# A change to a kernel

A Trainium2 kernel in Tile for eight cores. Each change is traced through the code before it is run; then its result is given, and at the end why.

## The inputs

From the reference program:

~~~python
D_MODEL = 1024
BATCH = 1
SEQ = 2048
DEPTH = 1
MIX_WIDTH = D_MODEL
SB_WIDTH = D_MODEL // 2
SB_HEADS = 8
SB_HEAD_DIM = SB_WIDTH // SB_HEADS
POOL_WIDTH = MIX_WIDTH - SB_WIDTH
POOL_WINDOWS = (2, 4, 8, 16)
POOL_GROUPS = len(POOL_WINDOWS)
POOL_GROUP_DIM = POOL_WIDTH // POOL_GROUPS
IN_WIDTH = 3 * SB_WIDTH + POOL_WIDTH
D_FF = -(-8 * D_MODEL // (3 * 256)) * 256
Q_BLOCK = 128
N_MOD = 6
EPS = 1e-6
kernel_name = "hybrid_stickbreak_pool_block"
_drawn_inputs = setup_float32
def setup_float32(seed: int = 0) -> dict:
    key = jax.random.key(0)
    ks = jax.random.split(key, 16)
    f32 = jnp.float32
    def nrm(k, shape, fan_in):
        return jax.random.normal(k, shape, f32) * fan_in ** -0.5
    def gain(k):
        return 1.0 + 0.05 * jax.random.normal(k, (DEPTH, D_MODEL), f32)
    return {
        "x": jax.random.normal(ks[0], (BATCH, SEQ, D_MODEL), f32),
        "c": jax.random.normal(ks[1], (BATCH, D_MODEL), f32),
        "w_cond": nrm(ks[2], (DEPTH, D_MODEL, N_MOD * D_MODEL), D_MODEL),
        "b_cond": 0.01 * jax.random.normal(ks[3], (DEPTH, N_MOD * D_MODEL), f32),
        "g_mix_pre": gain(ks[4]),
        "g_mix_post": gain(ks[5]),
        "w_in": nrm(ks[6], (DEPTH, D_MODEL, IN_WIDTH), D_MODEL),
        "w_pool": nrm(ks[7], (DEPTH, POOL_GROUPS, POOL_GROUP_DIM, POOL_GROUP_DIM), POOL_GROUP_DIM),
        "pool_scale": 1.0 + 0.1 * jax.random.normal(ks[8], (DEPTH, POOL_WIDTH), f32),
        "w_out": nrm(ks[9], (DEPTH, MIX_WIDTH, D_MODEL), MIX_WIDTH),
        "g_ffn_pre": gain(ks[10]),
        "g_ffn_post": gain(ks[11]),
        "w_gate": nrm(ks[12], (DEPTH, D_MODEL, D_FF), D_MODEL),
        "w_up": nrm(ks[13], (DEPTH, D_MODEL, D_FF), D_MODEL),
        "w_down": nrm(ks[14], (DEPTH, D_FF, D_MODEL), D_FF),
    }
def setup_float32(seed=0):
    import zlib
    import numpy as np
    out = dict(_drawn_inputs(seed))
    spreads = {}
    factors = {'b_cond': 3.724}
    for name, (base, spread) in spreads.items():
        noise = np.random.default_rng([zlib.crc32(name.encode()), seed]).standard_normal(out[name].shape)
        drawn = base * np.exp(spread * noise) if base else spread * noise
        out[name] = __import__('jax').numpy.asarray(drawn.astype(out[name].dtype))
    for name, factor in factors.items():
        out[name] = (out[name] * factor).astype(out[name].dtype)
    return out
def setup_inputs():
    return {k: jnp.asarray(v).astype(jnp.bfloat16) for k, v in setup_float32(0).items()}
~~~

## The kernel

This version passes the check below.

~~~python
import numpy as np
import ml_dtypes
from concourse import mybir
import concourse.bass as bass
from concourse.masks import make_identity
from concourse.libnrt import PhysicalAddress, get_dma_mask_from_physical, logical_to_physical_core_id
A = mybir.AluOpType
F = mybir.ActivationFunctionType
AX = mybir.AxisListType
BF = mybir.dt.bfloat16
F32 = mybir.dt.float32
EPS = 1e-6
WINS = (2, 4, 8, 16)
NFF = 22
NKT = 8
def input_shard_spec():
    eight = ("core_a", "core_b", "hbm")
    return {"w_cond": (None, eight, None), "c": (None, eight)}
def _bands():
    main = np.zeros((8, 2, 128, 4, 128), np.float32)
    halo = np.zeros((8, 3, 128, 4, 128), np.float32)
    j = np.arange(128)
    for r in range(8):
        for c in range(2):
            t = c * 1024 + r * 128 + j
            for g, win in enumerate(WINS):
                cnt = np.minimum(t + 1, win).astype(np.float32)
                for i in range(128):
                    main[r, c, i, g] = np.where((i <= j) & (i > j - win), 1.0 / cnt, 0.0) - (i == j)
                for p in range(16):
                    row = np.where(p - 16 > j - win, 1.0 / cnt, 0.0)
                    if r > 0:
                        halo[r, c, (r - 1) * 16 + p, g] = row
                    elif c == 1:
                        halo[r, 2, 7 * 16 + p, g] = row
    t = np.concatenate([main, halo], axis=1).transpose(0, 2, 1, 3, 4).reshape(1024, 5 * 512)
    return np.ascontiguousarray(t.astype(ml_dtypes.bfloat16))
def kernel(tc, ins, outs):
    with tc.manual_schedule(engines={mybir.EngineType.PE, mybir.EngineType.Activation, mybir.EngineType.DVE, mybir.EngineType.Pool, mybir.EngineType.SP}):
        _body(tc, ins, outs)
def _body(tc, ins, outs):
    nc = tc.nc
    G = [list(range(8))]
    out = outs[0]
    x = ins["x"]
    w_in = ins["w_in"]
    bands_d = nc.inline_tensor(_bands(), name="bands")
    A2A = dict(rearrange="R p S f -> S p R f")
    AG = dict(repeat="R p f -> S p R f")
    HAL = dict(repeat="R p c f -> S (R p) c f")
    def coll(dsts, srcs, pats):
        with tc.collective(replica_groups=G, shared_outs=dsts, sems=1) as cc:
            yield
            n = 0
            for d, src, pat in zip(dsts, srcs, pats):
                n += cc.remote_dma_broadcast_einops(d, src, remote_sem=cc.sems[0], **pat)
            cc.wait_inc(cc.sems[0], n, acquire=dsts)
        yield
    with tc.sbuf_pool(name="sb", bufs=1) as sb, tc.psum_pool(name="ps", bufs=1) as ps:
        def pd():
            return ps.tile([128, 512], F32, name="d", bufs=2)
        def pg():
            return ps.tile([128, 512], F32, name="g", bufs=2)
        def pz():
            return ps.tile([128, 512], F32, name="z", bufs=2)
        def pt():
            return ps.tile([128, 512], BF, name="t", bufs=1)
        def pat():
            return ps.tile([128, 512], BF, name="avb", tag="av", bufs=1)
        def pa():
            return ps.tile([128, 512], F32, name="av", tag="av", bufs=1)
        regA = sb.tile([128, 22528], BF, name="regA")
        win_t = regA[:, 0:16384].rearrange("p (k f) -> p k f", k=8)
        wc_t = regA[:, 16384:22528]
        wup = regA[:].rearrange("p (k f) -> p k f", k=8)
        wgate_t = sb.tile([128, 22528], BF, name="wgate")
        wgate = wgate_t[:].rearrange("p (k f) -> p k f", k=8)
        wout = sb.tile([128, 8, 1024], BF, name="wout")
        wpool = sb.tile([128, 4, 128], BF, name="wpool")
        xs = sb.tile([128, 2, 1024], BF, name="xs")
        band = sb.tile([128, 5, 4, 128], BF, name="band", tag="bx", bufs=1)
        ident = sb.tile([128, 128], BF, name="ident")
        onesb = sb.tile([128, 128], BF, name="onesb")
        onesf = sb.tile([128, 1], F32, name="onesf")
        nhalf = sb.tile([128, 1], F32, name="nhalf")
        maskb = sb.tile([128, 128], BF, name="maskb")
        ccol = sb.tile([128, 1], BF, name="ccol")
        vrow = sb.tile([128, 128], BF, name="vrow")
        vcol = sb.tile([128, 128], F32, name="vcol")
        rcv = [sb.tile([128, 8, 192], BF, name=f"rcv{c}") for c in range(2)]
        kk = sb.tile([128, 2048], BF, name="kk")
        us = sb.tile([128, 2, 512], BF, name="us")
        hal = sb.tile([128, 2, 512], BF, name="hal")
        jk = sb.tile([128, 512], BF, name="jk")
        mods = sb.tile([128, 48], F32, name="mods")
        acol = sb.tile([128, 2, 8], F32, name="acol")
        sc = sb.tile([128, 1], BF, name="sc")
        sg0 = sb.tile([128, 1], F32, name="sg0")
        nc.vector.memset(nhalf[:], -0.5)
        nc.scalar.activation(sg0[:], nhalf[:], F.Sigmoid)
        nc.vector.memset(onesb[:], 1.0)
        nc.vector.memset(onesf[:], 1.0)
        nc.vector.memset(vrow[:], 0.0)
        nc.vector.memset(us[:, 0], 0.0)
        make_identity(nc, ident[:])
        wrm = pd()
        def warm(n):
            for _ in range(n):
                nc.tensor.matmul(wrm[:], lhsT=onesb[:], rhs=us[:, 0], start=True, stop=True)
        warm(10)
        nc.sync.dma_start(out=ccol[:], in_=ins["c"][0, :].rearrange("(p o) -> p o", o=1))
        nc.sync.dma_start(out=wc_t[:, 0:1024], in_=ins["w_cond"][0, :, 0:1024])
        nc.sync.dma_start(out=wc_t[:, 1024:2048], in_=ins["w_cond"][0, :, 1024:2048])
        pid = nc.sync.partition_id()
        nc.sync.dma_start(out=xs[:, 0], in_=x[0, bass.ds(pid * 128, 128), :])
        nc.scalar.dma_start(out=vrow[0:48, :], in_=ins["b_cond"][0, :].rearrange("(r f) -> r f", f=128))
        for i, n in enumerate(("g_mix_pre", "g_mix_post", "g_ffn_pre", "g_ffn_post")):
            nc.scalar.dma_start(out=vrow[48 + 8 * i:56 + 8 * i, :], in_=ins[n][0, :].rearrange("(r f) -> r f", f=128))
        nc.scalar.dma_start(out=vrow[80:84, :], in_=ins["pool_scale"][0, :].rearrange("(r f) -> r f", f=128))
        def load_win(k):
            nc.sync.dma_start(out=win_t[:, k, 0:1536], in_=w_in[0, k * 128:(k + 1) * 128, 0:1536])
        load_win(0)
        def ms_tile():
            return sb.tile([128, 1], F32, name="ms", bufs=4)
        def rstd_a(ms):
            t = sb.tile([128, 1], F32, name="rt", bufs=2)
            if len(ms) == 1:
                nc.vector.tensor_scalar(t[:], ms[0], EPS, None, A.add)
            else:
                nc.vector.tensor_scalar(t[:], ms[0], ms[1], EPS, A.add, A.add)
            return t
        def rstd_b(t):
            r = sb.tile([128, 1], F32, name="rr", bufs=2)
            nc.gpsimd.tensor_tensor(r[:], t[:], nhalf[:], A.pow)
            return r
        def transp8(src_bf, alt=False):
            tps = [pt(), ps.tile([128, 512], BF, name="db", tag="d", bufs=2) if alt else pat()]
            for k in range(8):
                nc.tensor.transpose(tps[k // 4][:, (k % 4) * 128:(k % 4 + 1) * 128], src_bf[:, k * 128:(k + 1) * 128], ident[:])
            return tps
        def evac_mod(tps, a, sh):
            hT = sb.tile([128, 8, 128], BF, name="hT", bufs=2)
            for k in range(4):
                nc.scalar.activation(hT[:, k], tps[0][:, k * 128:(k + 1) * 128], F.Identity, bias=sh[:, k:k + 1], scale=a[:, k:k + 1])
                j = k + 4
                nc.vector.tensor_scalar(hT[:, j], tps[1][:, k * 128:(k + 1) * 128], a[:, j:j + 1], sh[:, j:j + 1], A.mult, A.add)
            return hT
        nc.scalar.activation(sg0[:], ccol[:], F.Sigmoid)
        nc.vector.tensor_tensor(sc[:], ccol[:], sg0[:], A.mult)
        def mod_mm(lo, hi, tile):
            for j in range(lo, hi):
                nc.tensor.matmul(tile[:, j - lo:j - lo + 1], lhsT=wc_t[:, j * 128:(j + 1) * 128], rhs=sc[:], start=True, stop=True)
        def mod_fin(lo, hi, mg):
            nc.vector.tensor_reduce(mods[:, lo:hi], mg[:].rearrange("p r f -> p f r"), AX.X, A.add)
            nc.vector.tensor_tensor(mods[:, lo:hi], mods[:, lo:hi], vcol[:, lo:hi], A.add)
        pm = pa()
        mod_mm(0, 16, pm)
        warm(4)
        msa = sb.tile([128, 16], F32, name="msa")
        mga = sb.tile([128, 8, 16], F32, name="mga")
        nc.vector.tensor_copy(msa[:], pm[:, 0:16])
        nc.vector.tensor_copy(win_t[:, 1, 0:1], msa[:, 0:1])
        load_win(1)
        nc.sync.dma_start(out=xs[:, 1], in_=x[0, bass.ds(pid * 128 + 1024, 128), :])
        for k in range(2, 8):
            load_win(k)
        def load_u(k):
            nc.sync.dma_start(out=win_t[:, k, 1536:2048], in_=w_in[0, k * 128:(k + 1) * 128, 1536:2048])
        for k in range(4):
            load_u(k)
        xns = []
        def x_chain(c):
            ms = [ms_tile(), ms_tile()]
            for h in range(2):
                nc.scalar.activation(jk[:], xs[:, c, h * 512:(h + 1) * 512], F.Square, scale=1.0 / 32, accum_out=ms[h][:])
            r = rstd_b(rstd_a([ms[0][:], ms[1][:]]))
            xn = sb.tile([128, 1024], BF, name="xn", bufs=1)
            nc.vector.tensor_scalar(xn[:], xs[:, c], r[:], None, A.mult)
            xns.append(xn)
        g0 = coll([mga[:]], [msa[:]], [AG])
        next(g0)
        next(g0)
        x_chain(0)
        for _ in g0:
            pass
        e1src = [[None], [None]]
        e1 = [coll([rcv[c][:]], e1src[c], [A2A]) for c in range(2)]
        next(e1[0])
        vtb = ps.tile([128, 512], BF, name="vtb", tag="g", bufs=2)
        nc.tensor.transpose(vtb[:, 0:128], vrow[:], ident[:])
        nc.vector.tensor_copy(vcol[:], vtb[:, 0:128])
        tp0 = transp8(xns[0])
        warm(3)
        mod_fin(0, 16, mga)
        nc.vector.scalar_tensor_tensor(acol[:, 0], mods[:, 8:16], 1.0, vcol[:, 48:56], A.add, A.mult)
        hT0 = evac_mod(tp0, acol[:, 0], mods[:, 0:8])
        x_chain(1)
        nc.gpsimd.memset(maskb[:], 0.0)
        nc.gpsimd.affine_select(maskb[:], maskb[:], [[-1, 128]], A.is_gt, -1e30, base=0, channel_multiplier=1)
        nc.gpsimd.memset(kk[64:128, :], 0.0)
        NM = 3
        mbuf = [sb.tile([128, 513], F32, name=f"m{i}") for i in range(NM)]
        pbuf = [sb.tile([128, 513], F32, name=f"P{i}") for i in range(4)]
        for i in range(NM):
            nc.vector.memset(mbuf[i][:, 512:513], 1.0)
        def proj_units(c, hT, mk):
            qp, kp = mk(), mk()
            vp = pg()
            for k in range(8):
                for h in range(8):
                    t = (qp, kp)[h // 4]
                    nc.tensor.matmul(t[:, (h % 4) * 128:(h % 4 + 1) * 128], lhsT=win_t[:, k, h * 128:(h + 1) * 128],
                                     rhs=hT[:, k], start=(k == 0 and h % 4 == 0), stop=(k == 7), skip_group_check=True)
                nc.tensor.matmul(vp[:], lhsT=hT[:, k], rhs=win_t[:, k, 1024:1536], start=(k == 0), stop=(k == 7))
                yield
            snd = sb.tile([128, 2048], BF, name="snd", tag="scr", bufs=1)[:, 0:1536].rearrange("p (h f) -> p h f", h=8)
            sv = snd.rearrange("p (a b) f -> p b a f", b=2)
            for b in range(2):
                nc.scalar.copy(sv[0:64, b, :, 0:128], qp[64 * b:64 * b + 64, :].rearrange("p (a t) -> p a t", a=4))
                nc.vector.tensor_copy(sv[64:128, b, :, 0:128], kp[64 * b:64 * b + 64, :].rearrange("p (a t) -> p a t", a=4))
            nc.scalar.copy(snd[:, :, 128:192], vp[:].rearrange("p (h f) -> p h f", h=8))
            if c == 0:
                nc.vector.memset(wc_t[:, 2048:2049], 0.0)
            e1src[c][0] = snd
            for _ in e1[c]:
                pass
            yield
        def copy_k(c):
            nc.vector.tensor_copy(kk[0:64, c * 1024:(c + 1) * 1024].rearrange("p (r t) -> p r t", r=8), rcv[c][64:128, :, 0:128])
        def u_units(hTs):
            for c in range(2):
                up = pg()
                for k in range(8):
                    nc.tensor.matmul(up[:], lhsT=hTs[c][:, k], rhs=win_t[:, k, 1536:2048], start=(k == 0), stop=(k == 7))
                    if k % 2 == 1:
                        yield
                nc.scalar.copy(us[:, c], up[:])
            yield
        gg = []
        msb = sb.tile([128, 32], F32, name="msb")
        mgb = sb.tile([128, 8, 32], F32, name="mgb")
        xb = coll([mgb[:], hal[:]], [msb[:], us[112:128, :, :]], [AG, HAL])
        def mods_b1():
            pm = pg()
            mod_mm(16, 48, pm)
            nc.vector.tensor_copy(msb[:], pm[:, 0:32])
        def mods_b2():
            mod_fin(16, 48, mgb)
            nc.vector.scalar_tensor_tensor(acol[:, 1], mods[:, 32:40], 1.0, vcol[:, 64:72], A.add, A.mult)
            gcs = []
            for i, (mo, go) in enumerate(((16, 56), (40, 72))):
                gc = sb.tile([128, 8], BF, name=f"gc{i}")
                nc.vector.tensor_tensor(gc[:], mods[:, mo:mo + 8], vcol[:, go:go + 8], A.mult)
                gcs.append(gc)
            yield
            for i in range(2):
                if i == 1:
                    yield "gg0"
                g = sb.tile([128, 1024], BF, name=f"gg{i}")
                for h in range(2):
                    gp = pd()
                    for j in range(4):
                        k = h * 4 + j
                        nc.tensor.matmul(gp[:, j * 128:(j + 1) * 128], lhsT=gcs[i][:, k:k + 1].to_broadcast([128, 128]), rhs=ident[:], start=True, stop=True, skip_group_check=True)
                    nc.scalar.copy(g[:, h * 512:(h + 1) * 512], gp[:])
                gg.append(g)
                yield
        pieces = []
        for tb in range(16):
            L = (tb + 1) * 128
            top = (L - 1) // 512
            for j in range(top, -1, -1):
                lo, hi = j * 512, min(j * 512 + 512, L)
                pieces.append(dict(tb=tb, lo=lo, n=hi - lo, diag=hi == L, first=j == top, last=j == 0))
        NC0 = sum(p["tb"] < 8 for p in pieces)
        NP = len(pieces)
        avt = {}
        def att_z(q):
            p = pieces[q]
            tb, lo, n = p["tb"], p["lo"], p["n"]
            z = pd() if q < 4 else pz()
            nc.tensor.matmul(z[:, 0:n], lhsT=rcv[tb // 8][:, tb % 8, 0:128], rhs=kk[:, lo:lo + n], start=True, stop=not p["diag"], skip_group_check=True)
            if p["diag"]:
                nc.tensor.matmul(z[:, n - 128:n], lhsT=ident[:], rhs=maskb[:], start=False, stop=True, skip_group_check=True)
            nc.scalar.activation(mbuf[q % NM][:, 512 - n:512], z[:, 0:n], F.Sigmoid, scale=-0.125)
        def att_scan(q):
            p = pieces[q]
            n = p["n"]
            m = mbuf[q % NM]
            P = pbuf[q % 4]
            o = 512 - n
            nc.vector.tensor_tensor_scan(P[:, o:513][:, ::-1], m[:, o:513][:, ::-1], onesf[:].to_broadcast([128, n + 1]),
                                         1.0 if p["first"] else pieces[q - 1]["carry"], A.mult, A.mult)
            p["carry"] = P[:, o:o + 1]
        def att_sub(q):
            p = pieces[q]
            n = p["n"]
            P = pbuf[q % 4]
            o = 512 - n
            p["w"] = w = sb.tile([128, 512], BF, name="w", bufs=5)
            eng = nc.gpsimd
            eng.tensor_tensor(w[:, 0:n], P[:, o + 1:513], P[:, o:512], A.subtract)
        def att_T(q):
            p = pieces[q]
            n = p["n"]
            tp = pt()
            for b in range(n // 128):
                nc.tensor.transpose(tp[:, b * 128:(b + 1) * 128], p["w"][:, b * 128:(b + 1) * 128], ident[:])
            p["wT"] = wT = sb.tile([128, 512], BF, name="wT", bufs=3)
            nc.scalar.copy(wT[:, 0:n], tp[:, 0:n])
        def att_av(q):
            p = pieces[q]
            tb, lo, n = p["tb"], p["lo"], p["n"]
            c, i = tb // 8, tb % 8
            if c not in avt:
                avt[c] = pa()
            for b in range(n // 128):
                sblk = lo // 128 + b
                nc.tensor.matmul(avt[c][:, i * 64:(i + 1) * 64], lhsT=p["wT"][:, b * 128:(b + 1) * 128],
                                 rhs=rcv[sblk // 8][:, sblk % 8, 128:192],
                                 start=(p["first"] and b == 0), stop=(p["last"] and b == n // 128 - 1), skip_group_check=True)
        LT, LA = 4, 5
        snd2s = {}
        rcv2s = [sb.tile([128, 8, 64], BF, name=f"rcv2{c}") for c in range(2)]
        e2src = [[None], [None]]
        e2 = [coll([rcv2s[c][:]], e2src[c], [A2A]) for c in range(2)]
        def att_done(c):
            snd2s[c] = sb.tile([128, 8, 64], BF, name="snd2", bufs=1)
            nc.scalar.copy(snd2s[c][:].rearrange("p i f -> p (i f)"), avt[c][:])
            e2src[c][0] = snd2s[c][:]
            for _ in e2[c]:
                pass
        def att_steps():
            for s in range(NP + LA):
                if s < NP:
                    att_z(s)
                if 0 <= s - 1 < NP:
                    att_scan(s - 1)
                if 0 <= s - 2 < NP:
                    att_sub(s - 2)
                yield s, 0
                if 0 <= s - LA < NP:
                    att_av(s - LA)
                    if s - LA == NC0 - 1:
                        att_done(0)
                    if s - LA == NP - 1:
                        att_done(1)
                if 0 <= s - LT < NP:
                    att_T(s - LT)
                yield s, 1
        def pool_units(c, mixT):
            pp = pg()
            for g in range(4):
                gs = slice(g * 128, (g + 1) * 128)
                nc.tensor.matmul(pp[:, gs], lhsT=us[:, c, gs], rhs=band[:, c, g], start=True, stop=False, skip_group_check=True)
                if c == 0:
                    nc.tensor.matmul(pp[:, gs], lhsT=hal[:, 0, gs], rhs=band[:, 2, g], start=False, stop=True, skip_group_check=True)
                else:
                    nc.tensor.matmul(pp[:, gs], lhsT=hal[:, 1, gs], rhs=band[:, 3, g], start=False, stop=False, skip_group_check=True)
                    nc.tensor.matmul(pp[:, gs], lhsT=hal[:, 0, gs], rhs=band[:, 4, g], start=False, stop=True, skip_group_check=True)
            pl = sb.tile([128, 512], BF, name="pl", bufs=1)
            nc.scalar.copy(pl[:], pp[:])
            yield
            py = pg()
            for g in range(4):
                gs = slice(g * 128, (g + 1) * 128)
                nc.tensor.matmul(py[:, gs], lhsT=wpool[:, g], rhs=pl[:, gs], start=True, stop=True, skip_group_check=True)
            for g in range(4):
                gs = slice(g * 128, (g + 1) * 128)
                nc.scalar.activation(mixT[:, 4 + g], py[:, gs], F.Copy, scale=vcol[:, 80 + g:81 + g])
            yield
        res = {}
        mixTs = [sb.tile([128, 8, 128], BF, name=f"mixT{c}") for c in range(2)]
        def mixer_units(c):
            mixT = mixTs[c]
            mx = [pg(), pg()] if c == 0 else [pz(), pz()]
            def mm(ks):
                for k in ks:
                    for h in range(2):
                        nc.tensor.matmul(mx[h][:], lhsT=mixT[:, k], rhs=wout[:, k, h * 512:(h + 1) * 512],
                                         start=(k == 4), stop=(k == 3))
            mm((4, 5))
            yield
            mm((6, 7))
            rcv2 = rcv2s[c]
            tp = pt()
            for k in range(4):
                nc.tensor.transpose(tp[:, k * 128:(k + 1) * 128], rcv2[:, 2 * k:2 * k + 2, :].rearrange("p a f -> p (a f)"), ident[:])
            nc.scalar.copy(mixT[:, 0:4].rearrange("p k t -> p (k t)"), tp[:, 0:512])
            yield
            mm((0, 1))
            mm((2, 3))
            x1 = sb.tile([128, 1024], F32, name="x10") if c == 0 else sb.tile([128, 1280], F32, name="x11", tag="bx", bufs=1)[:, 0:1024]
            ms = [ms_tile(), ms_tile()]
            for h in range(2):
                hs = slice(h * 512, (h + 1) * 512)
                nc.scalar.activation(jk[:], mx[h][:], F.Square, scale=1.0 / 32, accum_out=ms[h][:])
            yield
            nc.vector.tensor_tensor(x1[:, 0:512], mx[0][:], gg[0][:, 0:512], A.mult)
            yield
            r = rstd_b(rstd_a([ms[0][:], ms[1][:]]))
            nc.vector.tensor_tensor(x1[:, 512:1024], mx[1][:], gg[0][:, 512:1024], A.mult)
            yield
            ms2 = [ms_tile(), ms_tile()]
            for h in range(2):
                hs = slice(h * 512, (h + 1) * 512)
                nc.vector.scalar_tensor_tensor(x1[:, hs], x1[:, hs], r[:], xs[:, c, hs], A.mult, A.add)
                nc.scalar.activation(jk[:], x1[:, hs], F.Square, scale=1.0 / 32, accum_out=ms2[h][:])
                yield
            yield
            r2 = rstd_b(rstd_a([ms2[0][:], ms2[1][:]]))
            yield
            xn = sb.tile([128, 1024], BF, name="xn", bufs=1)
            for h in range(2):
                hs = slice(h * 512, (h + 1) * 512)
                nc.scalar.activation(xn[:, hs], x1[:, hs], F.Copy, scale=r2[:])
            yield
            res[c] = (x1, xn)
            yield
        def ffn_units(c):
            x1, xn = res[c]
            h2T = evac_mod(transp8(xn, alt=True), acol[:, 1], mods[:, 24:32])
            if c == 1:
                nc.scalar.activation(sg0[:], nhalf[:], F.Silu)
            yield
            hff = sb.tile([128, NFF, 128], BF, name="hff", bufs=1)
            for j in range(NFF // 2):
                gu = pg()
                for k in range(8):
                    for q in range(4):
                        W = wgate if q < 2 else wup
                        f = (2 * j + q % 2) * 128
                        nc.tensor.matmul(gu[:, q * 128:(q + 1) * 128], lhsT=W[:, k, f:f + 128], rhs=h2T[:, k],
                                         start=(k == 0 and q == 0), stop=(k == 7), skip_group_check=True)
                    if k % 2 == 1 and k < 7:
                        yield
                sg = sb.tile([128, 256], F32, name="sg", bufs=2)
                if c == 0:
                    nc.scalar.activation(sg[:], gu[:, 0:256], F.Sigmoid)
                    nc.vector.tensor_tensor(sg[:], sg[:], gu[:, 0:256], A.mult)
                else:
                    nc.scalar.activation(sg[:], gu[:, 0:256], F.Silu)
                nc.vector.tensor_tensor(hff[:, 2 * j:2 * j + 2].rearrange("p a t -> p (a t)"), sg[:], gu[:, 256:512], A.mult)
                yield
            gu_done[0] = 1
            dn = [pd(), pd()]
            for f in range(NFF):
                wd = wd_tiles.pop(0)
                for h in range(2):
                    nc.tensor.matmul(dn[h][:], lhsT=hff[:, f], rhs=wd[:, h * 512:(h + 1) * 512],
                                     start=(f == 0), stop=(f == NFF - 1))
                yield
            scr = sb.tile([128, 1024], F32, name="scr", tag="scr", bufs=1)
            ms = [ms_tile(), ms_tile()]
            for h in range(2):
                nc.scalar.activation(jk[:], dn[h][:], F.Square, scale=1.0 / 32, accum_out=ms[h][:])
            hs = slice(512, 1024)
            nc.vector.tensor_tensor(scr[:, hs], dn[1][:], gg[1][:, hs], A.mult)
            r = rstd_b(rstd_a([ms[0][:], ms[1][:]]))
            yield
            hs = slice(0, 512)
            nc.vector.tensor_tensor(scr[:, hs], dn[0][:], gg[1][:, hs], A.mult)
            yield
            for q in range(4):
                qs = slice(q * 256, (q + 1) * 256)
                nc.vector.scalar_tensor_tensor(xs[:, c, qs], scr[:, qs], r[:], x1[:, qs], A.mult, A.add)
            yield
        gat0 = tc.dram_tile([1024, 1024], BF, name="gat0")
        def gather(c):
            np_ = 1 if c == 0 else 4
            if c == 0:
                dsts = [gat0[:]]
                dst = lambda i, r: gat0[r * 128:(r + 1) * 128, :]
            else:
                ga = wgate_t[:, 0:8192].rearrange("p (i r f) -> p i r f", i=4, r=8)
                dsts = [ga[:, i] for i in range(4)]
                dst = lambda i, r: ga[:, i, r]
            w = 1024 // np_
            with tc.collective(replica_groups=G, shared_outs=dsts, sems=np_ + 1) as cc:
                yield
                if c == 0:
                    passed = cc.remote_sem_update_broadcast(cc.sems[1]).ins
                for arm in tc.SwitchCoreId([mybir.EngineType.Pool], n=128):
                    rank = arm.logical % 8
                    base = arm.logical - rank
                    phys = [logical_to_physical_core_id(base + r, arm.node_id_4, trn_type="TRN2") for r in range(8)]
                    masks = [get_dma_mask_from_physical(p, phys[0]) for p in phys]
                    to = PhysicalAddress.from_phys(phys[0], node_id=arm.node_id_4)
                    for i in range(np_):
                        cc.remote_dma(dst(i, rank), xs[:, c, i * w:(i + 1) * w], remote_sem=cc.sems[i], pid=to.pnc, routing_id=to.rid, dma_engine_mask=masks[rank])
                    if rank == 0:
                        for i in range(np_):
                            cc.wait_inc(cc.sems[i], sum(m.bit_count() for m in masks), acquire=[dsts[i]])
                if c == 0:
                    cc.wait_inc(cc.sems[1], passed.remote_sem_inc(), acquire=dsts)
            if c == 0:
                with tc.If(pid == 0):
                    for h in range(4):
                        nc.sync.dma_start(out=out[0, h * 256:(h + 1) * 256, :], in_=gat0[h * 256:(h + 1) * 256, :])
            else:
                for i in range(4):
                    eng = nc.scalar if i % 2 else nc.sync
                    eng.dma_start(out=out[0, 1024:2048, i * w:(i + 1) * w].rearrange("(r p) f -> p r f", p=128), in_=ga[:, i])
            yield
        def take(g, n=1):
            v = None
            for _ in range(n):
                try:
                    v = next(g)
                except StopIteration:
                    return "end"
            return v
        def drain(g):
            while take(g) != "end":
                pass
        p0 = proj_units(0, hT0, pd)
        take(p0, 2)
        hT1 = evac_mod(transp8(xns[1]), acol[:, 0], mods[:, 0:8])
        p1 = proj_units(1, hT1, pz)
        take(p0, 3)
        take(p1)
        take(p0, 2)
        take(p1)
        take(p0)
        take(p0)
        next(e1[1])
        take(p1, 4)
        for lo in range(2048, 6144, 352):
            hi = min(lo + 352, 6144)
            nc.sync.dma_start(out=wc_t[:, lo:hi], in_=ins["w_cond"][0, :, lo:hi])
        for k in range(4, 8):
            load_u(k)
        for q in range(5):
            nc.sync.dma_start(out=band[:, q].rearrange("p g f -> p (g f)"), in_=bands_d[bass.ds(pid * 128, 128), q * 512:(q + 1) * 512])
        nc.sync.dma_start(out=wpool[:], in_=ins["w_pool"][0].rearrange("g k d -> k g d"))
        for k in range(8):
            for lo, hi in ((0, 352), (352, 704), (704, 1024)):
                nc.sync.dma_start(out=wout[:, k, lo:hi], in_=ins["w_out"][0, k * 128:(k + 1) * 128, lo:hi])
        drain(p0)
        copy_k(0)
        wd_tiles = []
        gu_done = [0]
        def ffn_loads():
            for lo in range(0, 2816, 352):
                kn = 1 if lo < 1056 else 2
                for W, nm in ((wgate, "w_gate"), (wup, "w_up")):
                    for k in range(0, 8, kn):
                        nc.sync.dma_start(out=W[:, k:k + kn, lo:lo + 352],
                                          in_=ins[nm][0, k * 128:(k + kn) * 128, lo:lo + 352].rearrange("(k p) f -> p k f", p=128))
        def down_loads(c):
            for f in range(NFF):
                if c == 1 and f < 8:
                    wd = wout[:, f]
                else:
                    wdt = sb.tile([128, 1024], BF, name="wd", bufs=9)
                    wd = wdt[:]
                nc.sync.dma_start(out=wd, in_=ins["w_down"][0, f * 128:(f + 1) * 128, :])
                wd_tiles.append(wd)
        u = u_units([hT0, hT1])
        m0 = mixer_units(0)
        mb = None
        f0 = None
        for s, half in att_steps():
            if half == 0:
                if s >= 19 and f0 is None:
                    if take(m0) == "end":
                        f0 = ffn_units(0)
                if f0 is not None:
                    take(f0)
                continue
            if s < 2:
                take(p1)
            elif s == 3:
                take(p1)
            elif s == 4:
                drain(p1)
            elif s == 2:
                mods_b1()
            if 3 <= s < 9:
                take(u, 2)
            if s == 9:
                next(xb)
            elif s == 10:
                copy_k(1)
            elif s == 11:
                drain(u)
                for _ in xb:
                    pass
                ffn_loads()
                down_loads(0)
            elif s == 14:
                mb = mods_b2()
                take(mb)
                next(e2[0])
            elif s == 15:
                drain(pool_units(0, mixTs[0]))
            elif s == 16:
                while take(mb) != "gg0":
                    pass
            elif s == 28:
                drain(mb)
            elif s == 32:
                drain(pool_units(1, mixTs[1]))
            elif s >= 19 and f0 is None:
                if take(m0) == "end":
                    f0 = ffn_units(0)
            if s == NP - 2:
                next(e2[1])
            if f0 is not None:
                take(f0)
        m1 = mixer_units(1)
        for _ in range(2):
            take(m1)
            take(f0)
        take(f0, 3)
        take(m1)
        take(f0, 2)
        while take(m1) != "end":
            take(f0, 1)
        down_loads(1)
        drain(f0)
        g0 = gather(0)
        take(g0)
        f1 = ffn_units(1)
        take(f1, 2)
        drain(g0)
        g1 = gather(1)
        gu_done[0] = 0
        while gu_done[0] == 0:
            take(f1)
        take(f1, 3)
        take(g1)
        drain(f1)
        drain(g1)
~~~

## The check

Each version is built for the chip and then run in the instruction-level simulator with its race detector on. The run must end, and the outputs must be finite and agree with the reference within bounds. A version can fail by a data race, a semaphore race, a deadlock, NaN or inf, wrong values, a read of memory that it has not written, or a refusal by the build. The simulator fills memory that was never written with NaN and refuses most reads of bytes that still belong to an earlier tile. Tile gives a tile its slot at its first write; tiles of one tag take their slots in the order in which the code first writes them, while other ready work may be reordered; a deadlock over slots is found when the kernel is built. The race detector takes semaphore waits and drains, with what follows from them, as order. Queue order serves between TensorE's matmuls and transposes, except in the row-tile case below; on another engine it does not order a compute instruction's write after an earlier compute instruction's read, whatever the distance. It also counts as data races, when nothing orders them, two engines on one PSUM bank and 32-partition quadrant, reads included; two matmuls from different row tiles of one tiling mode into one bank and quadrant; and two Pool instructions in which different Q7 cores both read or both write the same 16 partitions, the cores being counted from each operand's start partition. A wait on an engine's compute instruction covers its earlier compute instructions. Most reads of SBUF or PSUM bytes last written under another tensor's name are refused, padding included.

## Change 1, to the kernel above

~~~diff
--- before.py
+++ after.py
@@ -47,7 +47,7 @@
     bands_d = nc.inline_tensor(_bands(), name="bands")
     A2A = dict(rearrange="R p S f -> S p R f")
     AG = dict(repeat="R p f -> S p R f")
-    HAL = dict(repeat="R p c f -> S (R p) c f")
+    HAL = dict(repeat="R p f -> S (R p) f")
     def coll(dsts, srcs, pats):
         with tc.collective(replica_groups=G, shared_outs=dsts, sems=1) as cc:
             yield
@@ -87,10 +87,11 @@
         ccol = sb.tile([128, 1], BF, name="ccol")
         vrow = sb.tile([128, 128], BF, name="vrow")
         vcol = sb.tile([128, 128], F32, name="vcol")
-        rcv = [sb.tile([128, 8, 192], BF, name=f"rcv{c}") for c in range(2)]
+        rcvs = sb.tile([128, 3072], BF, name="rcvs")
+        rcv = [rcvs[:, c * 1536:(c + 1) * 1536].rearrange("p (r f) -> p r f", r=8) for c in range(2)]
         kk = sb.tile([128, 2048], BF, name="kk")
-        us = sb.tile([128, 2, 512], BF, name="us")
-        hal = sb.tile([128, 2, 512], BF, name="hal")
+        us = [sb.tile([128, 512], BF, name=f"us{c}") for c in range(2)]
+        hal = [sb.tile([128, 512], BF, name=f"hal{c}") for c in range(2)]
         jk = sb.tile([128, 512], BF, name="jk")
         mods = sb.tile([128, 48], F32, name="mods")
         acol = sb.tile([128, 2, 8], F32, name="acol")
@@ -101,12 +102,12 @@
         nc.vector.memset(onesb[:], 1.0)
         nc.vector.memset(onesf[:], 1.0)
         nc.vector.memset(vrow[:], 0.0)
-        nc.vector.memset(us[:, 0], 0.0)
+        nc.vector.memset(us[0][:], 0.0)
         make_identity(nc, ident[:])
         wrm = pd()
         def warm(n):
             for _ in range(n):
-                nc.tensor.matmul(wrm[:], lhsT=onesb[:], rhs=us[:, 0], start=True, stop=True)
+                nc.tensor.matmul(wrm[:], lhsT=onesb[:], rhs=us[0][:], start=True, stop=True)
         warm(10)
         nc.sync.dma_start(out=ccol[:], in_=ins["c"][0, :].rearrange("(p o) -> p o", o=1))
         nc.sync.dma_start(out=wc_t[:, 0:1024], in_=ins["w_cond"][0, :, 0:1024])
@@ -222,28 +223,32 @@
             if c == 0:
                 nc.vector.memset(wc_t[:, 2048:2049], 0.0)
             e1src[c][0] = snd
+            if c == 1:
+                yield
             for _ in e1[c]:
                 pass
             yield
         def copy_k(c):
             nc.vector.tensor_copy(kk[0:64, c * 1024:(c + 1) * 1024].rearrange("p (r t) -> p r t", r=8), rcv[c][64:128, :, 0:128])
-        def u_units(hTs):
-            for c in range(2):
-                up = pg()
-                for k in range(8):
-                    nc.tensor.matmul(up[:], lhsT=hTs[c][:, k], rhs=win_t[:, k, 1536:2048], start=(k == 0), stop=(k == 7))
-                    if k % 2 == 1:
-                        yield
-                nc.scalar.copy(us[:, c], up[:])
+        def u_units(c, hT):
+            up = pg()
+            for k in range(8):
+                nc.tensor.matmul(up[:], lhsT=hT[:, k], rhs=win_t[:, k, 1536:2048], start=(k == 0), stop=(k == 7))
+                if k % 2 == 1:
+                    yield
+            nc.scalar.copy(us[c][:], up[:])
             yield
         gg = []
         msb = sb.tile([128, 32], F32, name="msb")
         mgb = sb.tile([128, 8, 32], F32, name="mgb")
-        xb = coll([mgb[:], hal[:]], [msb[:], us[112:128, :, :]], [AG, HAL])
+        xb = coll([mgb[:], hal[0][:]], [msb[:], us[0][112:128, :]], [AG, HAL])
+        yb = coll([hal[1][:]], [us[1][112:128, :]], [HAL])
         def mods_b1():
             pm = pg()
             mod_mm(16, 48, pm)
-            nc.vector.tensor_copy(msb[:], pm[:, 0:32])
+            yield
+            nc.scalar.copy(msb[:], pm[:, 0:32])
+            yield
         def mods_b2():
             mod_fin(16, 48, mgb)
             nc.vector.scalar_tensor_tensor(acol[:, 1], mods[:, 32:40], 1.0, vcol[:, 64:72], A.add, A.mult)
@@ -352,12 +357,12 @@
             pp = pg()
             for g in range(4):
                 gs = slice(g * 128, (g + 1) * 128)
-                nc.tensor.matmul(pp[:, gs], lhsT=us[:, c, gs], rhs=band[:, c, g], start=True, stop=False, skip_group_check=True)
+                nc.tensor.matmul(pp[:, gs], lhsT=us[c][:, gs], rhs=band[:, c, g], start=True, stop=False, skip_group_check=True)
                 if c == 0:
-                    nc.tensor.matmul(pp[:, gs], lhsT=hal[:, 0, gs], rhs=band[:, 2, g], start=False, stop=True, skip_group_check=True)
+                    nc.tensor.matmul(pp[:, gs], lhsT=hal[0][:, gs], rhs=band[:, 2, g], start=False, stop=True, skip_group_check=True)
                 else:
-                    nc.tensor.matmul(pp[:, gs], lhsT=hal[:, 1, gs], rhs=band[:, 3, g], start=False, stop=False, skip_group_check=True)
-                    nc.tensor.matmul(pp[:, gs], lhsT=hal[:, 0, gs], rhs=band[:, 4, g], start=False, stop=True, skip_group_check=True)
+                    nc.tensor.matmul(pp[:, gs], lhsT=hal[1][:, gs], rhs=band[:, 3, g], start=False, stop=False, skip_group_check=True)
+                    nc.tensor.matmul(pp[:, gs], lhsT=hal[0][:, gs], rhs=band[:, 4, g], start=False, stop=True, skip_group_check=True)
             pl = sb.tile([128, 512], BF, name="pl", bufs=1)
             nc.scalar.copy(pl[:], pp[:])
             yield
@@ -373,7 +378,7 @@
         mixTs = [sb.tile([128, 8, 128], BF, name=f"mixT{c}") for c in range(2)]
         def mixer_units(c):
             mixT = mixTs[c]
-            mx = [pg(), pg()] if c == 0 else [pz(), pz()]
+            mx = [pd(), pd()] if c == 0 else [pz(), pz()]
             def mm(ks):
                 for k in ks:
                     for h in range(2):
@@ -382,6 +387,7 @@
             mm((4, 5))
             yield
             mm((6, 7))
+            yield
             rcv2 = rcv2s[c]
             tp = pt()
             for k in range(4):
@@ -419,11 +425,14 @@
             yield
         def ffn_units(c):
             x1, xn = res[c]
-            h2T = evac_mod(transp8(xn, alt=True), acol[:, 1], mods[:, 24:32])
+            h2T = evac_mod(transp8(xn, alt=(c == 0)), acol[:, 1], mods[:, 24:32])
             if c == 1:
                 nc.scalar.activation(sg0[:], nhalf[:], F.Silu)
             yield
-            hff = sb.tile([128, NFF, 128], BF, name="hff", bufs=1)
+            if c == 0:
+                hff = sb.tile([128, NFF, 128], BF, name="hff")
+            else:
+                hff = rcvs[:, 0:NFF * 128].rearrange("p (f t) -> p f t", f=NFF)
             for j in range(NFF // 2):
                 gu = pg()
                 for k in range(8):
@@ -453,13 +462,10 @@
             scr = sb.tile([128, 1024], F32, name="scr", tag="scr", bufs=1)
             ms = [ms_tile(), ms_tile()]
             for h in range(2):
-                nc.scalar.activation(jk[:], dn[h][:], F.Square, scale=1.0 / 32, accum_out=ms[h][:])
-            hs = slice(512, 1024)
-            nc.vector.tensor_tensor(scr[:, hs], dn[1][:], gg[1][:, hs], A.mult)
+                g = 1 - h
+                nc.scalar.activation(jk[:], dn[g][:], F.Square, scale=1.0 / 32, accum_out=ms[g][:])
+                nc.vector.tensor_tensor(scr[:, h * 512:(h + 1) * 512], dn[h][:], gg[1][:, h * 512:(h + 1) * 512], A.mult)
             r = rstd_b(rstd_a([ms[0][:], ms[1][:]]))
-            yield
-            hs = slice(0, 512)
-            nc.vector.tensor_tensor(scr[:, hs], dn[0][:], gg[1][:, hs], A.mult)
             yield
             for q in range(4):
                 qs = slice(q * 256, (q + 1) * 256)
@@ -540,15 +546,14 @@
         copy_k(0)
         wd_tiles = []
         gu_done = [0]
-        def ffn_loads():
+        def ffn_loads(W, nm):
             for lo in range(0, 2816, 352):
-                kn = 1 if lo < 1056 else 2
-                for W, nm in ((wgate, "w_gate"), (wup, "w_up")):
+                    kn = 1 if nm == "w_gate" and lo < 2112 else 2
                     for k in range(0, 8, kn):
                         nc.sync.dma_start(out=W[:, k:k + kn, lo:lo + 352],
                                           in_=ins[nm][0, k * 128:(k + kn) * 128, lo:lo + 352].rearrange("(k p) f -> p k f", p=128))
-        def down_loads(c):
-            for f in range(NFF):
+        def down_loads(c, fs=range(NFF)):
+            for f in fs:
                 if c == 1 and f < 8:
                     wd = wout[:, f]
                 else:
@@ -556,76 +561,63 @@
                     wd = wdt[:]
                 nc.sync.dma_start(out=wd, in_=ins["w_down"][0, f * 128:(f + 1) * 128, :])
                 wd_tiles.append(wd)
-        u = u_units([hT0, hT1])
+        u0, u1 = u_units(0, hT0), u_units(1, hT1)
+        b1 = mods_b1()
         m0 = mixer_units(0)
-        mb = None
+        mb = mods_b2()
         f0 = None
+        plan = {
+            0: lambda: take(p1),
+            1: lambda: take(p1),
+            2: lambda: (take(p1), take(u0, 2)),
+            3: lambda: take(u0, 2),
+            4: lambda: (drain(p1), take(b1)),
+            5: lambda: (drain(u0), take(b1)),
+            7: lambda: next(xb),
+            9: lambda: (drain(xb), ffn_loads(wgate, "w_gate")),
+            10: lambda: copy_k(1),
+            12: lambda: take(mb),
+            13: lambda: next(e2[0]),
+            14: lambda: drain(pool_units(0, mixTs[0])),
+            15: lambda: [None for _ in iter(lambda: take(mb), "gg0")],
+            17: lambda: take(u1, 2),
+            18: lambda: (drain(u1), ffn_loads(wup, "w_up"), down_loads(0)),
+            21: lambda: next(yb),
+            22: lambda: drain(yb),
+            34: lambda: drain(mb),
+            36: lambda: drain(pool_units(1, mixTs[1])),
+            NP - 2: lambda: next(e2[1]),
+        }
         for s, half in att_steps():
-            if half == 0:
-                if s >= 19 and f0 is None:
-                    if take(m0) == "end":
-                        f0 = ffn_units(0)
-                if f0 is not None:
-                    take(f0)
-                continue
-            if s < 2:
-                take(p1)
-            elif s == 3:
-                take(p1)
-            elif s == 4:
-                drain(p1)
-            elif s == 2:
-                mods_b1()
-            if 3 <= s < 9:
-                take(u, 2)
-            if s == 9:
-                next(xb)
-            elif s == 10:
-                copy_k(1)
-            elif s == 11:
-                drain(u)
-                for _ in xb:
-                    pass
-                ffn_loads()
-                down_loads(0)
-            elif s == 14:
-                mb = mods_b2()
-                take(mb)
-                next(e2[0])
-            elif s == 15:
-                drain(pool_units(0, mixTs[0]))
-            elif s == 16:
-                while take(mb) != "gg0":
-                    pass
-            elif s == 28:
-                drain(mb)
-            elif s == 32:
-                drain(pool_units(1, mixTs[1]))
-            elif s >= 19 and f0 is None:
+            if half == 1 and s in plan:
+                plan[s]()
+            if s >= 19 - (1 - half) and f0 is None:
                 if take(m0) == "end":
                     f0 = ffn_units(0)
-            if s == NP - 2:
-                next(e2[1])
             if f0 is not None:
                 take(f0)
         m1 = mixer_units(1)
-        for _ in range(2):
+        for n in (2, 3, 2, 1):
             take(m1)
-            take(f0)
-        take(f0, 3)
-        take(m1)
-        take(f0, 2)
+            take(f0, n)
         while take(m1) != "end":
             take(f0, 1)
-        down_loads(1)
-        drain(f0)
+        down_loads(1, range(8))
+        while gu_done[0] == 0:
+            take(f0)
+        f1 = ffn_units(1)
+        while True:
+            take(f1)
+            if take(f0) == "end":
+                break
         g0 = gather(0)
         take(g0)
-        f1 = ffn_units(1)
+        take(f1, 3)
+        drain(g0)
+        down_loads(1, range(8, NFF))
+        gu_done[0] = 0
         take(f1, 2)
-        drain(g0)
         g1 = gather(1)
-        gu_done[0] = 0
         while gu_done[0] == 0:
             take(f1)
         take(f1, 3)
~~~

### Trace

1. Hunks in order.
   - HAL loses its `c` axis.
   - `rcv` becomes two views of one tile `rcvs` [128, 3072].
   - `us` and `hal` become lists of two tiles. The memset and `warm` use `us[0]`.
   - `proj_units(1)` gains a yield before its sends.
   - `u_units` takes one block.
   - `xb` carries mgb and hal[0]; a new `yb` carries hal[1].
   - `mods_b1` becomes a generator and copies on ScalarE.
   - Pool reads follow the new names.
   - `mx` for c=0 moves from tag g to tag d, and the mixer gains a yield.
   - `transp8` for c=1 uses tag av. `hff` for c=1 is a view of `rcvs`.
   - The FFN tail is reordered, the loads are split, and a `plan` table replaces the if chain. The tail of the kernel interleaves f1 with f0.

2. Space. `rcvs` is 6144 bytes per partition, as two 8x192 BF tiles were. `us` and `hal` keep 2048 each, and hff keeps one 5632-byte slot. No growth.

3. Piece counts. tb 0-3 give 1 piece each and tb 4-7 give 2, so NC0 = 12. tb 8-11 give 12 and tb 12-15 give 16, so NP = 40. Steps run s = 0..44. `att_done(0)` runs at s = 16 and `att_done(1)` at s = 44, each before the half-1 yield. Key NP-2 = 38 collides with no other key.

4. Is e1[1] sent before rcv[1] is needed? p1 has six yields taken before the loop. s=0 and s=1 give yields 7 and 8. s=2 evacuates qp, kp and vp, sets `e1src[1][0]` and stops at the new yield. s=4 drains it, so the sends and `wait_inc` are issued. First users: `copy_k(1)` at s=10 and `att_z(12)` with tb=8. Both are later.

5. Are rcv[0] and rcv[1] in one tile a race? Remote writes of e1[1] go to columns 1536:3072, while `copy_k(0)` and early attention read 0:1536. The bytes are disjoint. A coarse dependency would make the later acquire wait for reads already issued. Views as `shared_outs` already occur in `ga[:, i]`, and `rcv[c][:]` is contiguous.

6. First write of us[1] and hal[1]. Only us[0] gets the memset. us[1] is written whole by `nc.scalar.copy(us[c][:], up[:])` when u1 drains at s=18. `yb` is entered at s=21 and sent at s=22. Readers are `pool_units(1)` at s=36. hal[1] has 8 ranks x 16 rows = 128 rows from `us[1][112:128, :]`, so all partitions are filled. hal[0] comes likewise with xb.

7. xb sources. u0 takes 2 at s=2 and 2 at s=3, which is k=1,3,5,7; draining at s=5 copies us[0]. b1's matmuls issue at s=4 and its copy to msb at s=5. `next(xb)` is at s=7 and its sends at s=9. mgb is first read by `take(mb)` at s=12. ScalarE may read PSUM fp32 and write SBUF fp32, so the copy is legal.

8. Do collectives nest? e1[1] closes at s=4, xb spans 7-9, e2[0] 13-16, yb 21-22, e2[1] 38-44. None overlap. `drain` uses `take`, which ends on StopIteration.

9. wup overlays win_t. u1 reads `win_t[:, k, 1536:2048]` at s=17 and 18, and the wup loads follow `drain(u1)` in the same entry. The wgate loads at s=9 touch a separate tile. mod_mm's reads of wc_t came at s=4. All are accesses of regA, so Tile orders write after read.

10. Tag g, two slots: p0 vp, p1 vp, u0 up, b1 pm. pm at s=4 needs p1's vp, evacuated at s=2. Pool 0 uses pp and py at s=14, and u1 up at s=17-18. Then f0's gu tiles start. `pool_units(1)` at s=36 falls inside a live gu. f0 starts at s=24 (m0 has 12 yields: one at s=18 half 0, two per step from s=19, end at s=24 half 1). By s=36 half 0 it has 24 takes: one h2T and 23 gu, so j=5 after its third yield. pp then takes the other slot, and py takes the one pp frees after `nc.scalar.copy(pl[:], pp[:])`; the live gu needs neither.

11. Does mx on tag d deadlock? Order: z0..z3, two gp at s=15, mx0 and mx1 from s=18, db at s=24, two gp at s=34, dn pair. The last mx reads are m0's sixth segment, about s=21, ahead of db. db is read by evac_mod in the same take. gp is copied out at once. dn begins on f0's 46th take; att_steps end with f0 at 1 + 40 = 41 takes. Each tile's release precedes the next demand in PE order.

12. gg order. s=12 takes the first yield. At s=15 `iter(lambda: take(mb), "gg0")` consumes one None, after gg[0] is appended, then stops at "gg0". m0 reads gg[0] after s=20. gg[1] comes at s=34, before f0's tail.

13. m1 and f0. The loop `(2, 3, 2, 1)` brings f0 to 49 takes and m1 to 4. m1 needs 12 yields, adding 8 f0 takes: 57. That is 12 down blocks, so `gu_done` is already 1 and the while is skipped. f1 starts after m1 ended, so `res[1]` exists. f0 has 10 blocks, two tail yields and the end left, 13 iterations. f1 then stands at 13, +3, +2 = 18 takes, well below its 45 gu takes. The reset `gu_done[0] = 0` therefore cannot erase f1's flag, and f1 cannot pop before loads.

14. wd order. f0's 22 entries lead the list; the 8 wout entries follow, then 14 wd tiles after `drain(g0)`. wout is overwritten after m1's matmuls are issued, and Tile orders that. Of the 14 wd tiles nine get slots freed by f0 and five wait for f1's matmuls; the SP queue holds nothing those matmuls need behind the five loads. No cycle appears. f1's h2T needs hT1's slot, last read by u1.

15. hff in rcvs for f1. Last readers of rcv are attention matmuls, before s=45; all remote writes were acquired at s=4 or earlier. 22*128 = 2816 columns fit 3072. Every column is written by `hff[:, 2 * j:2 * j + 2]` before its down matmul, under the same tile name.

16. f1's transposes take t and av; `avt[1]` was copied out in `att_done(1)`. The tail reads dn[1] on ScalarE and dn[0] on VectorE, then swaps. The Trainium skill's PSUM page says two engines on one bank and quadrant collide. Tile orders same-bank pairs inside a tile, so the swap waits. Both ms halves are written before `rstd_a`. gg[1] columns match h, and the dn values are unchanged. VectorE has one PSUM input here.

17. gather(0) is entered after f0 ended, so xs[:, 0] is final. gather(1)'s `ga` overlays wgate and is entered after f1's gu phase.

18. Weighing. No fault was found. The riskiest new access is f1's hff over rcvs, closed by e1[1]'s acquire at `drain(p1)` and by attention ending before `f1 = ffn_units(1)`. The next is mx on tag d, closed by the release order of step 11. The forecast is that the version passes.

Verdict before the run: it passes the check (chance of passing: 83 in 100).

### Result

The version passed the check.

## Why change 1 passed

A near version deadlocked:

~~~text
concourse.bass_interp.DeadlockException: Deadlock detected!
Tile hff_2059 (needed by I-2101, InstTensorTensor from kernel.py::449) is waiting for a slot of tag 'hff' (without tag= or offset=, a tile's tag is its name) of pool 'sb' (bufs=1); all of that tag's slots are held by hff_1183.
Tile g_2148 (needed by I-2149, InstMatmult from kernel.py::439) is waiting for a slot of tag 'g' (without tag= or offset=, a tile's tag is its name) of pool 'ps' (bufs=2); all of that tag's slots are held by g_2060, g_2104.
[cut]
~~~

From that version to this one (the hunks that bear on the fault; 7 others are left out):

~~~diff
--- before.py
+++ after.py
@@ -88,5 +88,6 @@
         vrow = sb.tile([128, 128], BF, name="vrow")
         vcol = sb.tile([128, 128], F32, name="vcol")
-        rcv = [sb.tile([128, 8, 192], BF, name=f"rcv{c}") for c in range(2)]
+        rcvs = sb.tile([128, 3072], BF, name="rcvs")
+        rcv = [rcvs[:, c * 1536:(c + 1) * 1536].rearrange("p (r f) -> p r f", r=8) for c in range(2)]
         kk = sb.tile([128, 2048], BF, name="kk")
         us = [sb.tile([128, 512], BF, name=f"us{c}") for c in range(2)]
@@ -430,5 +430,8 @@
                 nc.scalar.activation(sg0[:], nhalf[:], F.Silu)
             yield
-            hff = sb.tile([128, NFF, 128], BF, name="hff", bufs=1)
+            if c == 0:
+                hff = sb.tile([128, NFF, 128], BF, name="hff")
+            else:
+                hff = rcvs[:, 0:NFF * 128].rearrange("p (f t) -> p f t", f=NFF)
             for j in range(NFF // 2):
                 gu = pg()
~~~

`f1` now runs before `f0` has finished. After `m1` ends, `f0` has had 57 takes: 1 for h2T, 44 for gate/up and 12 down blocks. The loop `take(f1)` then `take(f0)` therefore starts with 10 down blocks still reading `f0`'s `hff`. `f1`'s first multiply into its own `hff` falls at take 5, inside that loop.

The near version kept one `hff` slot. Its message says hff_2059, needed by I-2101, waits for hff_1183, while g_2148 waits behind g_2060 and g_2104. Those two `gu` tiles cannot be freed until the multiplies into `hff` run. The third `gu` starts at `f1`'s take 10, ahead of `f0`'s last down block in the same iteration. PE is in the `manual_schedule` set and follows the written order, so the matmul I-2149 stands before the block that would release hff_1183. That is the cycle.

`hff = rcvs[:, 0:NFF * 128]` for c == 1 removes the slot request: the tile already exists, so only the ordering against the earlier reads and remote writes of `rcv` remains. Those all come before `f1` in the written order, and 2816 of 3072 columns are used. The deciding rule is from the message: a tag's tile waits while all of that tag's slots are held.

On a chip. No chip run of this version is shown, and a pass in the simulator leaves that open.

The trace in hindsight. The forecast was right. Step 15 decided it: the overlay's earlier readers and remote writes are over, and every column is written before it is read. Step 13's counts (57 takes, 12 down blocks, 10 left) recount correctly. However, no step asked what `f1`'s early `gu` tiles would wait for, so the `hff` and tag `g` cycle that the overlay breaks went unnamed.

False: step 12, "m0 reads gg[0] after s=20"; the fifth segment of `m0` is taken at s=20, half 1. It does no harm, since gg[0] is appended at s=15. Step 13's "45 gu takes" counts the h2T take as well; the gate/up takes are 44, and 18 is below either number. The pass settles the doubts over slots on tags d, g and wd in the build.

To carry over. When a second pass of a generator is interleaved with the first one's tail, check each single-buffered tile both passes write. See whether the engine that must release it first meets, in written order, work of the second pass that waits on it.
